# A change to a kernel

A Trainium2 kernel in raw Bass. Each change is traced through the code before it is run; then its result is given, and at the end why.

## The inputs

From the reference program:

~~~python
D_MODEL = 1024
BATCH = 1
SEQ = 128
DEPTH = 2
DEC_BATCH = 1
DEC_SEQ = 256
PAST_LEN = 128
GRID_W = 64
N_EVEN = (DEPTH + 1) // 2
N_ODD = DEPTH // 2
H_A = 4
DK_A = 128
DV_A = D_MODEL // 2 // H_A
F_A = H_A * DK_A
CHUNK = 64
H_B = 8
KV_B = 2
G_B = H_B // KV_B
HD_B = D_MODEL // 2 // H_B
WINDOW = 128
QBLK = 128
H_C = 8
HD_C = D_MODEL // (2 * H_C)
D_FF = 4 * D_MODEL
ROPE_BASE = 10000.0
EPS = 1e-6
D_MIX = D_MODEL
EVEN_SIZES = (F_A, F_A, F_A, H_A * DV_A, H_A * DV_A, H_B * HD_B, KV_B * HD_B, KV_B * HD_B)
EVEN_COLS = 3 * F_A + 2 * H_A * DV_A + (H_B + 2 * KV_B) * HD_B
ODD_W = H_C * 2 * HD_C
ODD_COLS = 3 * ODD_W
kernel_name = "hybrid_dit_hgrn2_swa_diffattn_step"
F32 = jnp.float32
_drawn_inputs = setup_inputs
def setup_inputs(seed: int = 0) -> dict:
    key = jax.random.key(seed)
    ks = jax.random.split(key, 27)
    D = D_MODEL
    def nrm(k, shape, scale=1.0):
        return scale * jax.random.normal(k, shape, F32)
    return {
        'x_prompt': nrm(ks[0], (BATCH, SEQ, D)),
        'x_sample': nrm(ks[1], (DEC_BATCH, DEC_SEQ, D)),
        'cache_k_swa': nrm(ks[2], (DEC_BATCH, N_EVEN, PAST_LEN, KV_B, HD_B)),
        'cache_v_swa': nrm(ks[3], (DEC_BATCH, N_EVEN, PAST_LEN, KV_B, HD_B)),
        'state_hgrn': nrm(ks[4], (DEC_BATCH, N_EVEN, 2, H_A, DK_A, DV_A), 0.5),
        'cache_k_diff': nrm(ks[5], (DEC_BATCH, N_ODD, PAST_LEN, H_C, 2, HD_C)),
        'cache_v_diff': nrm(ks[6], (DEC_BATCH, N_ODD, PAST_LEN, H_C, 2 * HD_C)),
        'c': nrm(ks[7], (DEC_BATCH, D)),
        'c_ctx': nrm(ks[8], (D,)),
        'norm_w': 1.0 + nrm(ks[9], (DEPTH, 2, D), 0.02),
        'w_ada': nrm(ks[10], (DEPTH, D, 6 * D), 0.5 * D ** -0.5),
        'b_ada': nrm(ks[11], (DEPTH, 6 * D), 0.01),
        'w_in_even': nrm(ks[12], (N_EVEN, D, EVEN_COLS), D ** -0.5),
        'w_out_even': nrm(ks[13], (N_EVEN, D_MIX, D), D_MIX ** -0.5),
        'hgrn_lb_logits': nrm(ks[14], (N_EVEN, 2, F_A), 0.5),
        'hgrn_norm_w': 1.0 + nrm(ks[15], (N_EVEN, DV_A), 0.02),
        'swa_qnorm_w': 1.0 + nrm(ks[16], (N_EVEN, HD_B), 0.02),
        'swa_knorm_w': 1.0 + nrm(ks[17], (N_EVEN, HD_B), 0.02),
        'swa_sink': nrm(ks[18], (N_EVEN, H_B), 0.5),
        'w_in_odd': nrm(ks[19], (N_ODD, D, ODD_COLS), D ** -0.5),
        'w_out_odd': nrm(ks[20], (N_ODD, ODD_W, D), ODD_W ** -0.5),
        'diff_qnorm_w': 1.0 + nrm(ks[21], (N_ODD, HD_C), 0.02),
        'diff_knorm_w': 1.0 + nrm(ks[22], (N_ODD, HD_C), 0.02),
        'diff_lambda_p': nrm(ks[23], (N_ODD, 4, HD_C), 0.1),
        'diff_subln_w': 1.0 + nrm(ks[24], (N_ODD, 2 * HD_C), 0.02),
        'w_mlp1': nrm(ks[25], (DEPTH, D, D_FF), D ** -0.5),
        'w_mlp2': nrm(ks[26], (DEPTH, D_FF, D), D_FF ** -0.5),
    }
def setup_inputs(seed=0):
    import zlib
    import numpy as np
    out = dict(_drawn_inputs(seed))
    spreads = {}
    factors = {'cache_k_swa': 5.718,
     'cache_v_swa': 4.376,
     'state_hgrn': 8.0,
     'hgrn_norm_w': 8.0,
     'swa_qnorm_w': 8.0,
     'swa_knorm_w': 2.908,
     'swa_sink': 8.0,
     'diff_qnorm_w': 8.0,
     'diff_knorm_w': 3.52,
     'diff_subln_w': 32.994,
     'cache_k_diff': 8.0,
     'cache_v_diff': 8.0}
    for name, (base, spread) in spreads.items():
        noise = np.random.default_rng([zlib.crc32(name.encode()), seed]).standard_normal(out[name].shape)
        drawn = base * np.exp(spread * noise) if base else spread * noise
        out[name] = jnp.asarray(drawn.astype(out[name].dtype))
    for name, factor in factors.items():
        out[name] = (out[name] * factor).astype(out[name].dtype)
    return out
~~~

## The kernel

This version passes the check below. Parts that the changes do not touch are left out, as marked.

~~~python
import math
from contextlib import ExitStack
import numpy as np
import concourse.bass as bass
from concourse import mybir
F32 = mybir.dt.float32
F32R = mybir.dt.float32r
BF16 = mybir.dt.bfloat16
U8 = mybir.dt.uint8
I32 = mybir.dt.int32
ALU = mybir.AluOpType
ACT = mybir.ActivationFunctionType
AX = mybir.AxisListType
P = 128
D = 1024
KT = D // P
NTOK = 384
# ... lines 18 to 20 left out
H_A, H_B, H_C, HD = 4, 8, 8, 64
# ... lines 22 to 28 left out
U_EVEN, U_OUT_E, U_MLP0, U_ODD, U_OUT_O, U_MLP1 = 0, 13, 17, 49, 61, 65
# ... lines 30 to 40 left out
POS = {item: n for n, item in enumerate(STREAM)}
N_HG = 2 * (LEVELS + 1)
N_SWA = 12
EVEN_SIDE = {(6, 1): ["hg0"], (7, 0): ["hg1"], (7, 1): ["hg2"], (8, 0): ["hg3"], (8, 1): ["hg4"],
# ... lines 45 to 54 stand in the diff
def psum_uses():
    sc, tb, ob = [], ["vecs0", "vecs1"], []
    sc.append("norm0")
    for k in range(KT):
        tb += [f"x{k}", f"ada{k}"]
        ob.append(f"ada{k}")
    def swa(s):
        if s >= 2:
            tb.extend([f"swaP{s - 2}.0", f"swaP{s - 2}.1"])
            ob.append(f"swaO{s - 2}")
# ... lines 65 to 102 left out
    def diff(s):
        if s >= 3 and s % 3 == 2:
            tb.append(f"dN{(s - 3) // 3}")
        if 2 <= s < N_DIFF + 2:
            tb.append(f"dP{s - 2}")
        if s < N_DIFF:
            sc.append(f"d{s}")
        if s >= 2 and (s - 2) % 3 == 2:
            ob.append(f"dO{(s - 2) // 3}")
    for u in range(13):
        for half in range(2):
# ... lines 114 to 121 left out
def odd_slots(u, half):
    if u == 12:
        return list(range(18, N_DIFF + 3)) if half == 0 else []
    j = u // 3
    return [] if j == 0 else [6 * (j - 1) + 2 * (u % 3) + half]
# ... lines 127 to 130 left out
SC_USE, TB_USE, OB_USE = psum_uses()
def followed_by_swa(jobs, n):
    return n + 1 < len(jobs) and jobs[n + 1].startswith("swa")
def step_backbone_kernel(nc, t):
    ctx = ExitStack()
    with ctx:
        def sb(name, shape, dt=F32):
            return ctx.enter_context(nc.sbuf_tensor(name, shape, dt))
        def sem(name):
            return ctx.enter_context(nc.semaphore(name))
        xT = sb("xT", [P, KT, NTOK])
        opH = sb("opH", [P, KT, NTOK], F32R)
        opL = sb("opL", [P, KT, NTOK], F32R)
# ... lines 144 to 192 left out
        (dqT, dkT, dv, dkc, dvc, draw, dsq, dout, DP, DW, DPT, doT, ropeO, lamp) = arena([
            ("dqT", [P, H_C, NTOK], F32),
            ("dkT", [P, H_C, 512], F32),
            ("dv", [P, TT, D], F32),
            ("dkc", [P, D], F32),
            ("dvc", [P, D], F32),
# ... lines 199 to 209 left out
        SC = ctx.enter_context(nc.psum_tensor("SC", [P, 1024], F32))
        TB = ctx.enter_context(nc.psum_tensor("TB", [P, 512], F32))
        OB = ctx.enter_context(nc.psum_tensor("OB", [P, 512], F32))
# ... lines 213 to 221 left out
        sinkb = small[:, 56:64]
        mx, negm, dsink = small[:, 64:66], small[:, 66:68], small[:, 68:70]
# ... lines 224 to 243 left out
        sc_full, sc_free = sem("sc_full"), sem("sc_free")
        tb_full, tb_free = sem("tb_full"), sem("tb_free")
        ob_full, ob_free = sem("ob_full"), sem("ob_free")
# ... lines 247 to 250 left out
        scaled_set, oph_set, op_set = sem("scaled_set"), sem("oph_set"), sem("op_set")
# ... lines 252 to 254 left out
        tile_arg, tile_exp, tile_mul, s0_set = (sem(n) for n in ("tile_arg", "tile_exp", "tile_mul", "s0_set"))
        rope_tab, ss_set, rs_set, xr_set, rope_set = (
            sem(n) for n in ("rope_tab", "ss_set", "rs_set", "xr_set", "rope_set"))
        negm_set, exp_set, p_set = sem("negm_set"), sem("exp_set"), sem("p_set")
        dnegm_set, dw_set, lamr_set, lam_exp = sem("dnegm_set"), sem("dw_set"), sem("lamr_set"), sem("lam_exp")
# ... lines 260 to 342 left out
        def _(pe):
# ... lines 344 to 349 left out
            def gemm_half(u, half, form, moving, ready=None, order=range(KT), g=0):
                mH, mL = moving
                s = u % 2
                if half == 0:
                    pe.wait_ge(w_split, u + 1 + 8 * g)
                    if u >= 2:
                        pe.wait_ge(g_free[s], u // 2 + 4 * g)
                mm = None
                for n in range(4 * half, 4 * half + 4):
                    k = order[n]
                    if ready is not None:
                        ready(n)
                    first, last = n == 0, n == KT - 1
                    passes = ((wH, mH), (wH, mL), (wL, mH))
                    if form == "fm":
                        for m in range(2):
                            for q, (w, a) in enumerate(passes):
                                mm = pe.matmul(G[:, s, 512 * m:512 * m + NTOK], w[:, s, k, P * m:P * m + P],
                                               a[:, k, :], start=first and q == 0, stop=last and q == 2)
                    else:
                        for tt in range(TT):
                            for q, (w, a) in enumerate(passes):
                                mm = pe.matmul(G[:, s, UC * tt:UC * tt + UC], a[:, k, P * tt:P * tt + P],
                                               w[:, s, k, :], start=first and q == 0 and tt != 1,
                                               stop=last and q == 2, skip_group_check=True)
                if half == 1:
                    mm.then_inc(gemm_done, 1)
# ... lines 377 to 421 left out
            def op_ready(n_before):
                return lambda n: pe.wait_ge(op_set, n_before + n + 1)
# ... lines 424 to 441 left out
            def swa(s):
                if s >= 2:
                    swa_turn(s - 2, 0)
                if s < N_SWA:
                    ti, pair = s // 4, s % 4
# ... lines 447 to 459 left out
                if s >= 2:
                    b = s - 2
                    swa_turn(b, 1)
                    ti, pair = b // 4, b % 4
# ... lines 464 to 525 left out
            for u in range(13):
                form = "tok" if u in Q_SWA + KV_SWA + V_A else "fm"
                for half in range(2):
                    gemm_half(u, half, form, (opH, opL), op_ready(0) if u == 0 else None)
                    if half == 0:
                        ada_mm(8 + u)
                    even_jobs(EVEN_SIDE.get((u, half), []))
                ada_turn(8 + u)
            def tail_ada(a):
                if a > TAIL_ADA:
# ... lines 536 to 544 stand in the diff
                return vtok[:, tt, P * h:P * h + P]
            def hg_norm(h):
                take("tb", f"hgN{h}")
                pe.wait_ge(ob_free, OB_USE[f"hgO{h}"] + 1)
                pe.matmul(TB[:, 0:NTOK], ones[:, :], nbuf[:, h % 2, :], start=True, stop=True).then_inc(tb_full, 1)
            S0s = X[:, 0, 0:8, 0:P]
            for h in range(H_A):
                take("ob", f"hgO{h}")
# ... lines 553 to 557 left out
                for tt, terms in enumerate(sums):
                    for n, (w, a) in enumerate(terms):
                        mm = pe.matmul(OB[:, P * tt:P * tt + P], w, a, start=n == 0, stop=n == len(terms) - 1,
                                       skip_group_check=True)
                mm.then_inc(ob_full, 1)
# ... lines 563 to 573 stand in the diff
            last_norm_sums(1)
            def mlp_group(base, g, n_op, finish=None):
                for i in range(8):
                    ready = None
                    if i == 0:
                        ready = op_ready(n_op)
                    if i == 4:
                        done = 16 if base == U_MLP1 else 0
# ... lines 582 to 590 stand in the diff
            last_norm_sums(2)
            def diff(s):
                if s >= 3 and s % 3 == 2:
                    h = (s - 3) // 3
                    take("tb", f"dN{h}")
                    pe.wait_ge(ob_free, OB_USE[f"dO{h}"] + 1)
                    pe.matmul(TB[:, 0:NTOK], ones[:, :], nbuf[:, h % 2, :], start=True,
                              stop=True).then_inc(tb_full, 1)
                if 2 <= s < N_DIFF + 2:
                    b = s - 2
                    lo, hi = keys_of(b % 3)
                    take("tb", f"dP{b}")
                    pe.wait_ge(dw_set, b + 1)
                    for kt in range((hi - lo) // P):
                        mm = turn(TB[:, P * kt:P * kt + P], DW[:, b % 2, P * kt:P * kt + P])
                    mm.then_inc(tb_full, 1)
                if s < N_DIFF:
                    h, ti = s // 3, s % 3
                    lo, hi = keys_of(ti)
                    take("sc", f"d{s}")
                    pe.wait_ge(tb_free, TB_USE[f"t{3 * (h // 2) + 1}.1"] + 1)
                    for c in range(2):
                        mm = pe.matmul(SC[:, 512 * c:512 * c + hi - lo], dqT[64 * c:64 * c + 64, h, P * ti:P * ti + P],
                                       dkT[64 * c:64 * c + 64, h, lo:hi], start=True, stop=True)
                    mm.then_inc(sc_full, 1)
                if 2 <= s < N_DIFF + 2:
                    b = s - 2
                    h, ti = b // 3, b % 3
                    if ti == 0:
                        take("ob", f"dO{h}")
                        pe.wait_ge(g_free[(U_ODD + 3 * (h // 2) + 2) % 2], (U_ODD + 3 * (h // 2) + 2) // 2 + 1)
                    pe.wait_ge(tb_free, TB_USE[f"dP{b}"] + 1)
                    vals = [dv[:, 0, P * h:P * h + P]] if ti == 0 else \
                        [dv[:, 1, P * h:P * h + P], dv[:, 2, P * h:P * h + P], dvc[:, P * h:P * h + P]]
                    for n, v in enumerate(vals):
                        mm = pe.matmul(OB[:, P * ti:P * ti + P], v, DPT[:, P * n:P * n + P], start=n == 0,
                                       stop=n == len(vals) - 1, skip_group_check=True)
                    if ti == 2:
                        mm.then_inc(ob_full, 1)
# ... lines 630 to 643 left out
            for u in range(12):
                for half in range(2):
                    gemm_half(U_ODD + u, half, "tok", (opH, opL), op_ready(3 * KT) if u == 0 else None)
                    turns(u, half)
                    for s in odd_slots(u, half):
                        diff(s)
                    if half == 0:
                        ada_mm(36 + u)
                    else:
                        ada_turn(36 + u)
# ... lines 654 to 662 stand in the diff
            last_norm_sums(3)
            with pe.Fori(0, 3) as g:
                mlp_group(U_MLP1, g, 5 * KT)
            def turn_y(k):
# ... lines 667 to 676 left out
        def _(act):
            steps = [0]
            def settle(ins):
                steps[0] += 1
                ins.then_inc(act_step, 1)
                act.wait_ge(act_step, steps[0])
            def full(buf, name):
                uses, filled = {"sc": (SC_USE, sc_full), "tb": (TB_USE, tb_full), "ob": (OB_USE, ob_full)}[buf]
                act.wait_ge(filled, uses[name] + 1)
# ... lines 686 to 689 left out
            def split_high(u, pos, g=0):
# ... lines 691 to 693 left out
                act.activation(wH[:, u % 2, :, :], raw[:, pos % RAW, :, :], ACT.Copy).then_inc(w_high, 1)
# ... lines 695 to 697 left out
            def ada_copy(a):
                if a < 36:
                    full("ob", f"ada{a}")
                    act.activation(adarow[:, :], OB[:, 0:UC], ACT.Copy).then_inc(ob_free, 1)
                else:
                    full("tb", f"adaM{a}")
                    act.activation(adarow[:, :], TB[:, 0:UC], ACT.Copy).then_inc(tb_free, 1)
# ... lines 705 to 712 left out
            def norm_rstd(n):
                full("sc", f"norm{n}")
                act.activation(rstd[:, :], SC[:, 0:NTOK], ACT.Ln, bias=epsc[:, :], scale=1.0 / D).then_inc(sc_free, 1)
                act.wait_ge(sc_free, SC_USE[f"norm{n}"] + 1)
                act.activation(rstd[:, :], rstd[:, :], ACT.Exp, scale=-0.5).then_inc(rstd_set, 1)
            def shift(n):
                part = SH1 if n % 2 == 0 else SH2
                for k in range(KT):
# ... lines 721 to 724 left out
                    ins.then_inc(oph_set, 1)
            act.preload_act_table_set("natural_log_exp_and_others")
            full("tb", "vecs0")
            act.activation(vecs[:, 0:P], TB[:, 0:P], ACT.Copy).then_inc(tb_free, 1)
            full("tb", "vecs1")
            act.activation(vecs[:, P:P + 26], TB[:, 0:26], ACT.Copy).then_inc(tb_free, 1)
            act.wait_ge(tb_free, 2)
            act.activation(sgt, vecs[:, P:P + 16], ACT.Exp, scale=-1.0).then_inc(cexp_set, 1)
            act.wait_ge(lbmax_sub, 1)
            act.activation(lb, lb, ACT.Exp).then_inc(cexp_set, 1)
            act.wait_ge(ones_set, 1)
            for k in range(KT):
                full("tb", f"x{k}")
                act.activation(xT[:, k, :], TB[:, 0:NTOK], ACT.Copy).then_inc(tb_free, 1)
# ... lines 739 to 746 left out
            def gates(u):
# ... lines 748 to 756 left out
                act.activation(E[:, i, 0:768], e, ACT.Exp, scale=-1.0).then_inc(sig_set, 1)
# ... lines 758 to 760 left out
            def silu_part(dst, u):
                settle(act.activation(dst.rearrange("p (m n) -> p m n", m=2), unit_out(u, "fm"), ACT.Exp, scale=-1.0))
                settle(act.activation(dst, dst, ACT.Ln, bias=ones[:, 0:1]))
                act.activation(dst, dst, ACT.Exp, scale=-1.0).then_inc(silu_sig, 1)
            def qk_rs(n_ss, count):
                act.wait_ge(ss_set, n_ss)
                settle(act.activation(rs[:, 0:count], ss[:, 0:count], ACT.Ln, bias=epsc[:, :], scale=1.0 / HD))
                act.activation(rs[:, 0:count], rs[:, 0:count], ACT.Exp, scale=-0.5).then_inc(rs_set, 1)
            def hg_exps(i):
                if i // 2 < LEVELS:
                    act.wait_ge(hg_arg, i + 1)
                    e = E[:, i % 2, :].rearrange("p (a b) -> p a b", a=2)[:, :, 0:768]
                    act.activation(e, e, ACT.Exp).then_inc(hg_exp, 1)
            def swa(s):
                if s >= 2:
                    b = s - 2
                    nk = P if b // 4 == 0 else NTOK
# ... lines 778 to 783 stand in the diff
                    for hh in range(2):
                        ins = act.activation(swa_probs(s)[:, hh, 0:nk], SC[:, 512 * hh:512 * hh + nk], ACT.Exp,
                                             bias=negm[:, hh:hh + 1], scale=HD ** -0.5,
# ... lines 787 to 796 stand in the diff
                Xf = X[:, 0, :, :].rearrange("p (h s) n -> p h s n", h=H_A)
# ... lines 798 to 807 stand in the diff
                full("sc", "att8")
                act.activation(kk[:, 0, 0:8, :].rearrange("p a b -> p (a b)"), SC[:, :], ACT.Copy).then_inc(sc_free, 1)
                for d, name in enumerate(("kf_turned", "kb_turned")):
                    full("tb", name)
                    act.activation(kk[:, 1, 4 * d:4 * d + 4, :].rearrange("p a b -> p (a b)"), TB[:, :],
                                   ACT.Copy).then_inc(tb_free, 1)
                for d, name in enumerate(("state_f", "state_b")):
                    full("ob", name)
                    act.activation(X[:, 1, 4 * d:4 * d + 4, 0:P], OB[:, :].rearrange("p (a b) -> p a b", a=4),
                                   ACT.Copy).then_inc(ob_free, 1)
                act.wait_ge(ob_free, OB_USE["state_b"] + 1)
                act.dma_start(t["new_state_hgrn"][0, 0].rearrange("d h k v -> k (d h) v"),
                              X[:, 1, 0:8, 0:P]).then_inc(out_dma, 16)
            def even_jobs(jobs):
                for n, name in enumerate(jobs):
# ... lines 823 to 829 left out
                    elif kind == "tq":
                        for j in range(4):
                            full("tb", f"tq{j}")
                            act.activation(qT[:, j, :], TB[:, 0:NTOK], ACT.Copy).then_inc(tb_free, 1)
                    elif kind == "tk":
                        full("tb", "tk")
                        act.activation(kT[:, :], TB[:, :], ACT.Copy).then_inc(tb_free, 1)
# ... lines 837 to 842 left out
            def head_read(name, dst, sq):
                full("ob", name)
                act.activation(dst, OB[:, 0:NTOK], ACT.Copy)
                act.activation(sq, OB[:, 0:NTOK], ACT.Square).then_inc(ob_free, 1)
            def head_rstd(name, n):
# ... lines 848 to 852 left out
                act.activation(rstd[:, :], rstd[:, :], ACT.Exp, scale=-0.5).then_inc(ro_rstd, 1)
            for u in range(13):
# ... lines 855 to 866 left out
                elif u in V_A:
                    i = u - V_A[0]
                    act.activation(vtok[:, :, UC * i:UC * i + UC], unit_out(u, "tok").rearrange("p (a b) -> p a b", a=TT),
                                   ACT.Copy).then_inc(g_free[u % 2], 1)
                elif u in Q_SWA:
                    act.activation(swa_sq(u), unit_out(u, "tok"), ACT.Square)
                    act.activation(swa_raw(u), unit_out(u, "tok"), ACT.Copy).then_inc(g_free[u % 2], 1)
                else:
# ... lines 875 to 877 left out
                    act.activation(PB[:, 0:NTOK].rearrange("p (a b) -> p a b", a=TT), g3[:, :, 0:P], ACT.Copy)
                    act.activation(vout[:, :, :], g3[:, :, P:UC], ACT.Copy).then_inc(g_free[u % 2], 1)
                even_jobs(EVEN_SIDE.get((u, 1), []))
                split(u + 2)
                if u in Q_SWA + KV_SWA:
                    qk_rs(u - Q_SWA[0] + 1, 12 if u in Q_SWA else 6)
                if u == 5:
                    hg_exps(0)
# ... lines 886 to 894 stand in the diff
                if h:
                    head_rstd(f"hgN{h - 1}", h - 1)
                if h < 3:
                    ada_copy(33 + h)
            for h in range(H_A):
                act.wait_ge(ro_set, h + 1)
                act.activation(opH[:, h, :], hq[:, 3 * h:3 * h + 3, :].rearrange("p a b -> p (a b)"),
                               ACT.Copy).then_inc(oph_set, 1)
# ... lines 903 to 909 left out
            def mlp_group(base, g, pos, n_hid, last, turned_out=None, finish=None):
                for i in range(8):
                    u = base + i
                    if i == 0:
# ... lines 914 to 920 stand in the diff
                            act.wait_ge(relu2_set, n_hid + i - 1 + 4 * g)
                        r = relu[:, u % 2, :]
                        act.activation(r.rearrange("p (m n) -> p m n", m=2),
                                       G[:, u % 2, :].rearrange("p (m n) -> p m n", m=2)[:, :, 0:NTOK],
                                       ACT.Relu).then_inc(g_free[u % 2], 1)
                        act.wait_ge(g_free[u % 2], (u // 2 + 1) + 4 * g)
                        act.activation(hidH[:, 2 * i:2 * i + 2, :].rearrange("p a b -> p (a b)"), r,
# ... lines 928 to 933 stand in the diff
            b0, b1 = POS["u", U_MLP0], POS["u", U_MLP1]
            with act.Fori(0, 3) as g:
                mlp_group(U_MLP0, g, b0, 0, False)
            mlp_group(U_MLP0 + 24, 0, b0 + 24, 12, False,
                      finish=lambda u, tile0: squares(2, u, tile0))
# ... lines 939 to 942 left out
            act.activation(lam2, lam2, ACT.Exp).then_inc(lam_exp, 1)
            def diff(s):
                if s >= 3 and s % 3 == 2:
                    h = (s - 3) // 3
                    head_rstd(f"dN{h}", H_A + h)
                if 2 <= s < N_DIFF + 2:
                    b = s - 2
                    nk = P if b % 3 == 0 else NTOK
                    full("tb", f"dP{b}")
                    act.activation(DPT[:, 0:nk], TB[:, 0:nk], ACT.Copy).then_inc(tb_free, 1)
                if s < N_DIFF:
                    nk = P if s % 3 == 0 else NTOK
                    act.wait_ge(dnegm_set, s + 1)
                    if s >= 2:
                        act.wait_ge(dw_set, s - 1)
                    for c in range(2):
                        ins = act.activation(DP[:, s % 2, c, 0:nk], SC[:, 512 * c:512 * c + nk], ACT.Exp,
                                             bias=negm[:, c:c + 1], scale=HD ** -0.5,
                                             accum_out=dssum[:, s % 2, c:c + 1])
                    ins.then_inc(sc_free, 1)
                if s >= 2 and (s - 2) % 3 == 2:
                    h = (s - 2) // 3
                    head_read(f"dO{h}", doT[:, h, :], nbuf[:, h % 2, :])
            def turned(u, half):
                for name in odd_turns(u, half):
                    full("tb", name)
                    if name.startswith("kc"):
                        n = int(name[2])
                        act.activation(dkT[:, 4 * n:4 * n + 4, NTOK:512], TB[:, :].rearrange("p (a b) -> p a b", a=4),
                                       ACT.Copy).then_inc(tb_free, 1)
                    else:
                        dst = (dqT, dkT)[(u - 2) % 3]
                        act.activation(dst[:, 2 * ((u - 2) // 3) + int(name[-1]), 0:NTOK], TB[:, 0:NTOK],
                                       ACT.Copy).then_inc(tb_free, 1)
            for u in range(12):
# ... lines 978 to 982 left out
                part, j = u % 3, u // 3
                if part < 2:
                    if j:
                        act.wait_ge(rope_set, 3 + 2 * j + part - 1)
                    act.activation(dsq[:, part, :], g, ACT.Square)
                    act.activation(draw[:, part, :], g, ACT.Copy).then_inc(g_free[(U_ODD + u) % 2], 1)
                else:
                    act.activation(dv[:, :, UC * j:UC * j + UC], g.rearrange("p (a b) -> p a b", a=TT),
                                   ACT.Copy).then_inc(g_free[(U_ODD + u) % 2], 1)
                turned(u, 1)
                for s in odd_slots(u, 1):
                    diff(s)
                split(U_ODD + u + 2)
                if part < 2:
                    qk_rs(3 + 2 * j + part + 1, 12)
# ... lines 998 to 1008 stand in the diff
                    split(U_OUT_O + u + 2)
                squares(3, U_OUT_O + u, 2 * u)
            norm_rstd(3)
            shift(3)
# ... lines 1013 to 1016 left out
            def copy_y(k):
                full("tb", f"y{k}")
                act.activation(yout[:, :, P * k:P * k + P], TB[:, 0:NTOK].rearrange("p (a b) -> p a b", a=TT),
                               ACT.Copy).then_inc(tb_free, 1)
# ... lines 1021 to 1024 left out
        def _(dve):
            steps = [0]
            def settle(ins):
                steps[0] += 1
                ins.then_inc(dve_step, 1)
                dve.wait_ge(dve_step, steps[0])
            def full(buf, name):
                uses, filled = {"sc": (SC_USE, sc_full), "tb": (TB_USE, tb_full)}[buf]
                dve.wait_ge(filled, uses[name] + 1)
            def split_low(u, g=0, pos=None):
                pos = POS["u", u] if pos is None else pos
                dve.wait_ge(w_high, u + 1 + 8 * g)
                dve.tensor_tensor(wL[:, u % 2, :, :], raw[:, pos % RAW, :, :], wH[:, u % 2, :, :].bitcast(F32),
                                  ALU.subtract).then_inc(w_split, 1)
            def ada(a):
# ... lines 1040 to 1044 left out
                dve.tensor_reduce(adat, src, AX.X, ALU.add).then_inc(tb_free, 1)
# ... lines 1046 to 1048 left out
            def scales(n, n_mods):
                dve.wait_ge(mods_set, n_mods)
                part = SC1 if n % 2 == 0 else SC2
                sc = mods[:, n // 2, KT * part:KT * part + KT, :]
                w = normw[:, n, :].rearrange("p (t o) -> p t o", o=1).broadcast_to([P, KT, 2])
                settle(dve.scalar_tensor_tensor(scale1[:, n, :, :], sc, 1.0, w, ALU.add, ALU.mult))
            def modulate(n, n_op):
                part = SH1 if n % 2 == 0 else SH2
                spans = ((0, P), (P, NTOK))
                dve.wait_ge(rstd_set, n + 1)
                for k in range(KT + 1):
                    if k < KT:
                        if k >= 2:
                            dve.wait_ge(op_set, n_op + k - 1)
                        for c, (a, b) in enumerate(spans):
                            ins = dve.scalar_tensor_tensor(nbuf[:, k % 2, a:b], xT[:, k, a:b],
                                                           scale1[:, n, k, c:c + 1], rstd[:, a:b], ALU.mult, ALU.mult)
                        ins.then_inc(scaled_set, 1)
                    if k:
                        q = k - 1
                        dve.wait_ge(oph_set, n_op + q + 1)
                        dve.wait_ge(scaled_set, KT * n + q + 1)
                        for c, (a, b) in enumerate(spans):
                            ins = dve.scalar_tensor_tensor(opL[:, q, a:b], nbuf[:, q % 2, a:b],
# ... lines 1073 to 1075 left out
            def residual(u, gate, layer, tile0, g=0):
                dve.wait_ge(gemm_done, u + 1 + 8 * g)
                for m in range(2):
                    k = tile0 + m
                    for c, (a, b) in enumerate(((0, P), (P, NTOK))):
                        ins = dve.scalar_tensor_tensor(xT[:, k, a:b], G[:, u % 2, 512 * m + a:512 * m + b],
# ... lines 1082 to 1119 left out
            def silu_mul(dst, u, n, scale):
# ... lines 1121 to 1123 left out
                dve.scalar_tensor_tensor(d, g, scale, d, ALU.mult, ALU.mult).then_inc(g_free[u % 2], 1)
            def qk_norm(sq, u, count):
                dve.wait_ge(g_free[u % 2], u // 2 + 1)
                dve.tensor_reduce(ss[:, 0:count], sq.rearrange("p (a b) -> p a b", b=HD), AX.X, ALU.add).then_inc(ss_set, 1)
            def qk_scale(raw3, n, count):
                dve.wait_ge(rs_set, n)
                x3 = raw3.rearrange("p (a b) -> p a b", b=HD)
                dve.tensor_tensor(x3, x3, rs[:, 0:count].rearrange("p (a o) -> p a o", o=1).broadcast_to([P, count, HD]),
                                  ALU.mult).then_inc(xr_set, 1)
            def hg_muls(i):
# ... lines 1134 to 1147 left out
                dve.tensor_tensor(q, q, hq[:, 6 * grp:6 * grp + 6, :].rearrange("p a b -> p (a b)"), ALU.mult)
                ek = E[:, grp, 1024:1792].rearrange("p (c h j) -> p c h j", h=2, j=hf)
                for d in range(2):
                    src = kk[:, d, 6 * grp:6 * grp + 6, :].rearrange("p a (c h j) -> p (a c) h j", h=2, j=hf)
                    ins = dve.tensor_tensor(ek[:, :, d, :], ek[:, :, d, :], src[:, :, d, :], ALU.mult)
                ins.then_inc(hg_mul, 1)
            def hg_pick(i):
                grp, lev = i % 2, i // 2
                full("sc", f"hg{i}")
                dve.copy_predicated(att[:, 6 * grp:6 * grp + 6, :],
# ... lines 1158 to 1174 stand in the diff
                    dve.wait_ge(exp_set, s)
                    if b >= 2:
                        dve.wait_ge(tb_full, TB_USE[f"swaP{b - 2}.1"] + 1)
                    settle(dve.tensor_tensor(den, ssum[:, b % 2, :], esink[:, b % 2, :], ALU.add))
                    settle(dve.reciprocal(rden[:, b % 2, :], den))
                    for hh in range(2):
# ... lines 1181 to 1193 stand in the diff
            def even_jobs(jobs):
                for n, name in enumerate(jobs):
                    kind, i = job(name)
                    if kind == "hg":
# ... lines 1198 to 1200 left out
                    elif kind == "swa":
                        swa(i)
# ... lines 1203 to 1206 left out
            def low_part(k, src, n_oph):
                dve.wait_ge(oph_set, n_oph)
                dve.tensor_tensor(opL[:, k, :], src, opH[:, k, :].bitcast(F32), ALU.subtract).then_inc(op_set, 1)
            for u in range(13):
# ... lines 1211 to 1226 left out
                if u in Q_SWA + KV_SWA:
                    count = 12 if u in Q_SWA else 6
                    qk_scale(swa_raw(u)[:, 0:HD * count], u - 5, count)
                if u == 5:
                    hg_muls(0)
            for n, name in enumerate(EVEN_TAIL):
# ... lines 1233 to 1240 stand in the diff
                    dve.scalar_tensor_tensor(x, x, w, rstd[:, :], ALU.mult, ALU.mult).then_inc(ro_set, 1)
                else:
                    settle(dve.scalar_tensor_tensor(x, x, w, rstd[:, :], ALU.mult, ALU.mult))
                    dve.tensor_tensor(x, x, gate, ALU.mult).then_inc(ro_set, 1)
# ... lines 1245 to 1260 left out
            def mlp_group(layer, base, g, pos, n_hid, last):
                for i in range(8):
# ... lines 1263 to 1265 left out
                    if i < 4:
                        dve.wait_ge(relu2_set, n_hid + i + 1 + 4 * g)
                        dve.wait_ge(relu_sq, n_hid + i + 1 + 4 * g)
                        dve.tensor_tensor(hidL[:, 2 * i:2 * i + 2, :].rearrange("p a b -> p (a b)"), relu2[:, u % 2, :],
                                          hidH[:, 2 * i:2 * i + 2, :].rearrange("p a b -> p (a b)").bitcast(F32),
                                          ALU.subtract).then_inc(hid_set, 1)
# ... lines 1272 to 1283 left out
            dve.wait_ge(odd_in, 16 * 3)
            for n in range(2):
                settle(dve.tensor_tensor(lamp[:, 2 * n, :], lamp[:, 2 * n, :], lamp[:, 2 * n + 1, :], ALU.mult))
            dve.tensor_reduce(lam2, lamp[:, 0:4:2, :], AX.X, ALU.add).then_inc(lamr_set, 1)
# ... lines 1288 to 1300 stand in the diff
                    dve.wait_ge(sc_free, SC_USE[f"d{b}"] + 1)
                    if b >= 2:
                        dve.wait_ge(tb_full, TB_USE[f"dP{b - 2}"] + 1)
                    dp, dw, r = DP[:, b % 2, :, 0:nk], DW[:, b % 2, 0:nk], drden[:, b % 2, :]
                    settle(dve.reciprocal(r, dssum[:, b % 2, :]))
                    settle(dve.tensor_tensor(r[:, 1:2], r[:, 1:2], lam, ALU.mult))
# ... lines 1307 to 1312 stand in the diff
            for u in range(12):
                part, j = u % 3, u // 3
                for s in odd_slots(u, 0):
                    diff(s)
                if part < 2:
                    qk_norm(dsq[:, part, :], U_ODD + u, 12)
                else:
                    dve.wait_ge(g_free[(U_ODD + u) % 2], (U_ODD + u) // 2 + 1)
                for s in odd_slots(u, 1):
                    diff(s)
                ada(36 + u)
                split_low(U_ODD + u + 2)
# ... lines 1325 to 1332 stand in the diff
                if u < 3:
                    split_low(U_OUT_O + u + 2)
            scales(3, 48)
            modulate(3, 5 * KT)
# ... lines 1337 to 1340 left out
        def _(pool):
            steps = [0]
            def settle(ins):
                steps[0] += 1
                ins.then_inc(pool_step, 1)
                pool.wait_ge(pool_step, steps[0])
# ... lines 1347 to 1350 left out
            def tables(dst, w0):
                for n in range(2):
                    for cs in range(2):
                        w = wrow[:, w0 + n:w0 + n + 1, :].broadcast_to([P, 2, HD])
                        ins = pool.tensor_tensor(dst[:, n, cs, :, :], trig[:, cs, :, :], w, ALU.mult)
# ... lines 1356 to 1359 left out
            def keys(u):
                d, i = u // 2, u % 2
                pool.wait_ge(f_set, u + 1)
                pool.tensor_scalar(kk[:, d, 6 * i:6 * i + 6, :].rearrange("p a b -> p (a b)"), E[:, i, 0:768], -1.0, 1.0,
                                   ALU.mult, ALU.add).then_inc(k_set, 1)
            def hg_args(i):
# ... lines 1366 to 1371 left out
                if i >= 2:
                    pool.wait_ge(sc_full, SC_USE[f"hg{i - 2}"] + 1)
# ... lines 1374 to 1385 left out
                pool.tensor_tensor(k[:, :, :, 1, :], halves(1, 0)[:, :, :, 1, :], mid(1),
                                   ALU.subtract).then_inc(hg_arg, 1)
            def rope(x, tmp, tab, w, out, heads):
# ... lines 1389 to 1393 left out
                for tt in range(2):
                    for o in range(2):
                        ins = pool.tensor_tensor(out[:, 1 + tt, :, o::2], out[:, 1 + tt, :, o::2],
                                                 tmp[:, tt, :, 1 - o::2], ALU.add)
                return ins
            def even_unit_rope(u):
# ... lines 1400 to 1402 left out
                x = swa_raw(u)[:, 0:3 * HD * heads].rearrange("p (t h d) -> p t h d", t=TT, d=HD)
                tmp = swa_sq(u)[:, 0:2 * HD * heads].rearrange("p (t h d) -> p t h d", t=2, d=HD)
                if u in Q_SWA:
                    out = qout[:, :, :].rearrange("p t (h o d) -> p t h o d", o=2, d=HD)[:, :, :, n, :]
                else:
                    out = kout[:, :, :].rearrange("p t (h d) -> p t h d", d=HD)
# ... lines 1409 to 1415 stand in the diff
                ins.then_inc(s0_set, 1)
            def tile_args():
                pool.wait_ge(sc_full, SC_USE["hg15"] + 1)
                Xf = X[:, 0, :, :].rearrange("p (h s) n -> p h s n", h=H_A)
                Xb = X[:, 1, :, :].rearrange("p (h s) n -> p h s n", h=H_A)
                qb = E[:, 0, 1024:2048].rearrange("p (h s n) -> p h s n", h=H_A, s=2)
                kf = E[:, 1, 0:1024].rearrange("p (h s n) -> p h s n", h=H_A, s=2)
                pool.tensor_tensor(qb, Xb[:, :, 1:3, P:P + 1].broadcast_to([P, H_A, 2, P]), Xb[:, :, 1:3, 0:P], ALU.subtract)
                pool.tensor_tensor(kf, Xf[:, :, 0:2, P:P + 1].broadcast_to([P, H_A, 2, P]), Xf[:, :, 0:2, 1:129],
                                   ALU.subtract).then_inc(tile_arg, 1)
# ... lines 1426 to 1451 left out
            def relu_squares(base, g, n_hid):
                for i in range(4):
# ... lines 1454 to 1457 left out
                    pool.tensor_tensor(relu2[:, u % 2, :], relu[:, u % 2, :], relu[:, u % 2, :],
                                       ALU.mult).then_inc(relu2_set, 1)
# ... lines 1460 to 1462 left out
            for j in range(4):
                for part in range(2):
                    pool.wait_ge(xr_set, 3 + 2 * j + part + 1)
                    if j:
                        pool.wait_ge(tb_full, TB_USE[f"t{3 * (j - 1) + part}.1"] + 1)
# ... lines 1468 to 1472 left out
                    rope(x, tmp, ropeO[:, part], wrow[:, 2 + part:3 + part, :], out, 4).then_inc(rope_set, 1)
# ... lines 1474 to 1490 left out
def shape_constants():
# ... lines 1492 to 1504 left out
    half = HD // 2
# ... lines 1506 to 1530 left out
~~~

## The check

Each version is built for the chip and then run in the instruction-level simulator with its race detector on. The run must end, and the outputs must be finite and agree with the reference within bounds. A version can fail by a data race, a semaphore race, a deadlock, NaN or inf, wrong values, a read of memory that it has not written, or a refusal by the build. The simulator fills memory that was never written with NaN and refuses most reads of bytes that still belong to an earlier tile.

## Change 1, to the kernel above

~~~diff
--- before.py
+++ after.py
@@ -45,10 +45,11 @@
              (9, 0): ["hg5", "tq"]}
 for _n in range(7):
     EVEN_SIDE[((19 + _n) // 2, (19 + _n) % 2)] = ["tk"] * (_n == 0) + [f"hg{6 + _n}", f"swa{_n}"]
-EVEN_TAIL = ["swa7", "hg13", "swa8", "hg14", "swa9", "hg15", "swa10", "swa11", "pre", "swa12", "swa13", "tile"]
+EVEN_TAIL = ["swa7", "hg13", "swa8", "hg14", "swa9", "hg15", "swa10", "swa11", "swa12", "swa13", "pre", "tile"]
 TAIL_ADA = 21
 EVEN_JOBS = [j for n in range(2 * 13) for j in EVEN_SIDE.get((n // 2, n % 2), [])] + EVEN_TAIL
 N_DIFF = 3 * H_C
+ODD_OUT_SLOTS = [20, 23]
 def job(name):
     kind = name.rstrip("0123456789")
     return kind, int(name[len(kind):] or 0)
@@ -536,9 +537,14 @@
                     ada_turn(a - 1)
                 if a < 36:
                     ada_mm(a)
+            SWA_FIRST = [4, 5, 6, 7, 0, 1, 2, 3]
+            def out_half(u, half):
+                gemm_half(u, half, "fm", (opH, opL), op_ready(KT) if u == 13 else None, SWA_FIRST)
             for n, name in enumerate(EVEN_TAIL):
                 even_jobs([name])
                 tail_ada(TAIL_ADA + n)
+                if name == "pre":
+                    out_half(13, 0)
             pe.wait_ge(sc_free, SC_USE["att8"] + 1)
             pe.wait_ge(s0_set, 1)
             def v_of(tt, h):
@@ -563,11 +569,13 @@
                 if h:
                     hg_norm(h - 1)
                 tail_ada(33 + h)
+                if h == 2:
+                    out_half(14, 0)
             hg_norm(H_A - 1)
-            SWA_FIRST = [4, 5, 6, 7, 0, 1, 2, 3]
             for u in range(13, 17):
                 for half in range(2):
-                    gemm_half(u, half, "fm", (opH, opL), op_ready(KT) if u == 13 else None, SWA_FIRST)
+                    if half == 1 or u > 14:
+                        out_half(u, half)
                     if half == 0 and u > 13:
                         norm_sum(1, 2 * (u - 14))
                         norm_sum(1, 2 * (u - 14) + 1)
@@ -582,9 +590,8 @@
                         ready = lambda n: pe.wait_ge(hid_set, done + 4 * g + n // 2 + 1) if n % 2 == 0 else None
                     for half in range(2):
                         gemm_half(base + i, half, "fm", (opH, opL) if i < 4 else (hidH, hidL), ready, g=g)
-                        if finish is not None and half == 0 and i > 4:
-                            finish(2 * (i - 5))
-                            finish(2 * (i - 5) + 1)
+                        if finish is not None and i > 4:
+                            finish(2 * (i - 5) + half)
             with pe.Fori(0, 3) as g:
                 mlp_group(U_MLP0, g, 2 * KT)
             mlp_group(U_MLP0, 3, 2 * KT, lambda k: norm_sum(2, k))
@@ -654,9 +661,13 @@
             turns(12, 0)
             for s in odd_slots(12, 0):
                 diff(s)
+                if s in ODD_OUT_SLOTS:
+                    u = ODD_OUT_SLOTS.index(s)
+                    gemm_half(U_OUT_O + u, 0, "fm", (opH, opL), op_ready(4 * KT) if u == 0 else None)
             for u in range(4):
                 for half in range(2):
-                    gemm_half(U_OUT_O + u, half, "fm", (opH, opL), op_ready(4 * KT) if u == 0 else None)
+                    if half == 1 or u > 1:
+                        gemm_half(U_OUT_O + u, half, "fm", (opH, opL), op_ready(4 * KT) if u == 0 else None)
                     if u and half == 0:
                         norm_sum(3, 2 * u - 2)
                         norm_sum(3, 2 * u - 1)
@@ -778,6 +789,8 @@
                     for hh in range(2):
                         full("tb", f"swaP{b}.{hh}")
                         act.activation(PT[:, NTOK * hh:NTOK * hh + nk], TB[:, 0:nk], ACT.Copy).then_inc(tb_free, 1)
+                    full("ob", f"swaO{b}")
+                    act.activation(obuf[:, b % 4, P * (b // 4):P * (b // 4) + P], OB[:, 0:P], ACT.Copy).then_inc(ob_free, 1)
                 if s < N_SWA:
                     nk = P if s // 4 == 0 else NTOK
                     act.wait_ge(negm_set, s + 1)
@@ -787,10 +800,6 @@
                                              accum_out=ssum[:, s % 2, hh:hh + 1])
                     ins.then_inc(sc_free, 1)
                     act.activation(esink[:, s % 2, :], dsink, ACT.Exp).then_inc(exp_set, 1)
-                if s >= 2:
-                    b = s - 2
-                    full("ob", f"swaO{b}")
-                    act.activation(obuf[:, b % 4, P * (b // 4):P * (b // 4) + P], OB[:, 0:P], ACT.Copy).then_inc(ob_free, 1)
             def tile_exps():
                 act.wait_ge(tile_arg, 1)
                 full("sc", "hg15")
@@ -798,10 +807,10 @@
                 Xb = X[:, 1, :, :].rearrange("p (h s) n -> p h s n", h=H_A)
                 def part(e, n):
                     return E[:, e, 1024 * n:1024 * n + 1024].rearrange("p (h s n) -> p h s n", h=H_A, s=2)
-                act.activation(part(0, 0), Xf[:, :, 1:3, 1:129], ACT.Exp)
-                act.activation(part(0, 1), part(0, 1), ACT.Exp)
-                act.activation(part(1, 0), part(1, 0), ACT.Exp)
-                act.activation(part(1, 1), Xb[:, :, 0:3:2, 0:P], ACT.Exp)
+                act.activation(part(0, 0), Xf[:, :, 1:3, 1:129], ACT.Exp).then_inc(tile_exp, 1)
+                act.activation(part(0, 1), part(0, 1), ACT.Exp).then_inc(tile_exp, 1)
+                act.activation(part(1, 0), part(1, 0), ACT.Exp).then_inc(tile_exp, 1)
+                act.activation(part(1, 1), Xb[:, :, 0:3:2, 0:P], ACT.Exp).then_inc(tile_exp, 1)
                 act.activation(tot[:, 0, :], Xf[:, :, 1, P], ACT.Exp)
                 act.activation(tot[:, 1, :], Xb[:, :, 2, P], ACT.Exp).then_inc(tile_exp, 1)
             def tile():
@@ -886,9 +895,10 @@
             for n, name in enumerate(EVEN_TAIL):
                 even_jobs([name])
                 ada_copy(TAIL_ADA + n)
-            act.wait_ge(ob_free, OB_USE[f"swaO{N_SWA - 1}"] + 1)
-            for n in range(4):
-                act.activation(opH[:, 4 + n, :], obuf[:, n, :], ACT.Copy).then_inc(oph_set, 1)
+                if name == "swa13":
+                    act.wait_ge(ob_free, OB_USE[f"swaO{N_SWA - 1}"] + 1)
+                    for k in range(4):
+                        act.activation(opH[:, 4 + k, :], obuf[:, k, :], ACT.Copy).then_inc(oph_set, 1)
             for h in range(H_A + 1):
                 if h < H_A:
                     head_read(f"hgO{h}", hq[:, 3 * h:3 * h + 3, :].rearrange("p a b -> p (a b)"), nbuf[:, h % 2, :])
@@ -914,7 +924,6 @@
                         split_high(u + 1, pos + 1, g)
                     if turned_out is not None and i > 4:
                         turned_out(2 * (i - 5))
-                        turned_out(2 * (i - 5) + 1)
                     if i < 4:
                         act.wait_ge(gemm_done, u + 1 + 8 * g)
                         if i >= 2:
@@ -928,6 +937,8 @@
                                        ACT.Square).then_inc(relu_sq, 1)
                     if i <= 5 or (i == 6 and not last):
                         split_high(u + 2, pos + i + 2, g)
+                    if turned_out is not None and i > 4:
+                        turned_out(2 * (i - 5) + 1)
                     if finish is not None and i >= 4:
                         finish(u, 2 * (i - 4))
             act.wait_ge(out_dma, 16 * 3)
@@ -998,11 +1009,15 @@
             turned(12, 0)
             act.wait_ge(g_free[(U_ODD + 11) % 2], (U_ODD + 11) // 2 + 1)
             act.dma_start(t["new_v_diff"][0, 0].rearrange("s h e -> s (h e)"), dv[:, 0, :]).then_inc(out_dma, 16)
-            for s in odd_slots(12, 0):
-                diff(s)
-            for h in range(H_C):
+            def head_high(h):
                 act.wait_ge(ro_set, H_A + h + 1)
                 act.activation(opH[:, h, :], doT[:, h, :], ACT.Copy).then_inc(oph_set, 1)
+            for s in odd_slots(12, 0):
+                if s in range(19, 23):
+                    head_high(s - 19)
+                diff(s)
+            for h in range(4, H_C):
+                head_high(h)
             for u in range(4):
                 act.wait_ge(gemm_done, U_OUT_O + u + 1)
                 if u < 3:
@@ -1158,17 +1173,6 @@
                                     masks[:, lev:lev + 1, :].broadcast_to([P, 6, P]),
                                     SC[:, 0:768].rearrange("p (a b) -> p a b", a=6)).then_inc(sc_free, 1)
             def swa(s):
-                if s < N_SWA:
-                    ti, pair = s // 4, s % 4
-                    nk = P if ti == 0 else NTOK
-                    sk = sinkb[:, 2 * pair:2 * pair + 2]
-                    full("sc", f"swa{s}")
-                    settle(dve.tensor_reduce(mx, SC[:, :].rearrange("p (a b) -> p a b", a=2)[:, :, 0:nk], AX.X, ALU.max))
-                    settle(dve.scalar_tensor_tensor(mx, mx, HD ** -0.5, sk, ALU.mult, ALU.max))
-                    if s:
-                        dve.wait_ge(exp_set, s)
-                    dve.tensor_tensor(dsink, sk, mx, ALU.subtract)
-                    dve.tensor_scalar(negm, mx, -1.0, None, ALU.mult).then_inc(negm_set, 1)
                 if 1 <= s < N_SWA + 1:
                     b = s - 1
                     nk = P if b // 4 == 0 else NTOK
@@ -1181,13 +1185,24 @@
                         p = swa_probs(b)[:, hh, 0:nk]
                         ins = dve.tensor_scalar(p, p, rden[:, b % 2, hh:hh + 1], None, ALU.mult)
                     ins.then_inc(p_set, 1)
+                if s < N_SWA:
+                    ti, pair = s // 4, s % 4
+                    nk = P if ti == 0 else NTOK
+                    sk = sinkb[:, 2 * pair:2 * pair + 2]
+                    full("sc", f"swa{s}")
+                    settle(dve.tensor_reduce(mx, SC[:, :].rearrange("p (a b) -> p a b", a=2)[:, :, 0:nk], AX.X, ALU.max))
+                    settle(dve.scalar_tensor_tensor(mx, mx, HD ** -0.5, sk, ALU.mult, ALU.max))
+                    if s:
+                        dve.wait_ge(exp_set, s)
+                    dve.tensor_tensor(dsink, sk, mx, ALU.subtract)
+                    dve.tensor_scalar(negm, mx, -1.0, None, ALU.mult).then_inc(negm_set, 1)
             def tile():
-                dve.wait_ge(tile_exp, 1)
                 q4 = hq[:, :, :].rearrange("p (h s) n -> p h s n", h=H_A)
                 kf = kk[:, 0, :, :].rearrange("p (h s) n -> p h s n", h=H_A)
                 kb = kk[:, 1, :, :].rearrange("p (h s) n -> p h s n", h=H_A)
                 for e, n, src in ((0, 0, q4[:, :, 1:3, :]), (0, 1, q4[:, :, 1:3, :]),
                                   (1, 0, kf[:, :, 0:2, :]), (1, 1, kb[:, :, 0:3:2, :])):
+                    dve.wait_ge(tile_exp, 2 * e + n + 1)
                     x = E[:, e, 1024 * n:1024 * n + 1024].rearrange("p (h s n) -> p h s n", h=H_A, s=2)
                     ins = dve.tensor_tensor(x, x, src, ALU.mult)
                 ins.then_inc(tile_mul, 1)
@@ -1233,8 +1248,9 @@
                 even_jobs([name])
                 if n:
                     ada(TAIL_ADA + n - 1)
-            for n in range(4):
-                low_part(4 + n, obuf[:, n, :], KT + n + 1)
+                if name == "swa13":
+                    for k in range(4):
+                        low_part(4 + k, obuf[:, k, :], KT + k + 1)
             def head_scale(n, x, w, gate):
                 dve.wait_ge(ro_rstd, n + 1)
                 if gate is None:
@@ -1288,13 +1304,6 @@
             dve.wait_ge(lam_exp, 1)
             settle(dve.scalar_tensor_tensor(lam, lam2[:, 1:2], LAM_INIT, lam2[:, 0:1], ALU.subtract, ALU.subtract))
             def diff(s):
-                if s < N_DIFF:
-                    nk = P if s % 3 == 0 else NTOK
-                    full("sc", f"d{s}")
-                    settle(dve.tensor_reduce(mx, SC[:, :].rearrange("p (a b) -> p a b", a=2)[:, :, 0:nk], AX.X, ALU.max))
-                    if s:
-                        dve.wait_ge(sc_free, SC_USE[f"d{s - 1}"] + 1)
-                    dve.tensor_scalar(negm, mx, -HD ** -0.5, None, ALU.mult).then_inc(dnegm_set, 1)
                 if 1 <= s < N_DIFF + 1:
                     b = s - 1
                     nk = P if b % 3 == 0 else NTOK
@@ -1307,6 +1316,13 @@
                     settle(dve.tensor_scalar(dw, dp[:, 1, :], r[:, 1:2], None, ALU.mult))
                     dve.scalar_tensor_tensor(dw, dp[:, 0, :], r[:, 0:1], dw, ALU.mult,
                                              ALU.add).then_inc(dw_set, 1)
+                if s < N_DIFF:
+                    nk = P if s % 3 == 0 else NTOK
+                    full("sc", f"d{s}")
+                    settle(dve.tensor_reduce(mx, SC[:, :].rearrange("p (a b) -> p a b", a=2)[:, :, 0:nk], AX.X, ALU.max))
+                    if s:
+                        dve.wait_ge(sc_free, SC_USE[f"d{s - 1}"] + 1)
+                    dve.tensor_scalar(negm, mx, -HD ** -0.5, None, ALU.mult).then_inc(dnegm_set, 1)
                 if s >= 3 and s % 3 == 2:
                     h = (s - 3) // 3
                     head_scale(H_A + h, doT[:, h, :], subs, None)
@@ -1325,8 +1341,10 @@
                 if part < 2:
                     qk_scale(draw[:, part, :], 3 + 2 * j + part + 1, 12)
             for s in odd_slots(12, 0):
+                if s in range(19, 23):
+                    low_part(s - 19, doT[:, s - 19, :], 4 * KT + s - 18)
                 diff(s)
-            for h in range(H_C):
+            for h in range(4, H_C):
                 low_part(h, doT[:, h, :], 4 * KT + h + 1)
             for u in range(4):
                 residual(U_OUT_O + u, G1, 1, 2 * u)
@@ -1409,7 +1427,7 @@
                 qk = 0 if u in Q_SWA else 1
                 rope(x, tmp, ropeE[:, qk], wrow[:, qk:qk + 1, :], out, heads).then_inc(rope_set, 1)
             def states():
-                pool.wait_ge(tile_exp, 1)
+                pool.wait_ge(tile_exp, 5)
                 for d in range(2):
                     w = tot[:, d, :].rearrange("p (h o) -> p h o", o=1).broadcast_to([P, H_A, P])
                     ins = pool.tensor_tensor(X[:, 0, 4 * d:4 * d + 4, 0:P], S0[:, d, :, :], w, ALU.mult)
~~~

### Trace

1. The diff, hunk by hunk:
 - `EVEN_TAIL`: "pre" moves behind "swa13". `ODD_OUT_SLOTS = [20, 23]` is new.
 - PE even tail: `out_half(13, 0)` after "pre" and `out_half(14, 0)` at h == 2. Both write G and wait on w_split, g_free and op_set.
 - PE mlp: `finish` runs once per half (SC or TB).
 - PE odd tail: `gemm_half(U_OUT_O + u, 0, ...)` after `diff(20)` and `diff(23)`; the later loop skips those halves.
 - ACT `swa`: the swaO read (OB to obuf) moves before the exps.
 - ACT `tile_exps`: five increments of tile_exp instead of one.
 - ACT tail: obuf to opH[4..7] right after "swa13".
 - ACT mlp: the second `turned_out` moves behind `split_high(u + 2)`.
 - ACT odd tail: `head_high(0..3)` before `diff(19..22)`, and 4..7 after the loop.
 - DVE `swa`: normalising block before the max block. `tile` waits tile_exp 1..4.
 - DVE tail: `low_part(4 + k)` after "swa13".
 - DVE `diff`: weight block before the max block. Odd tail: `low_part(0..3)` before `diff(19..22)`, and 4..7 after the loop.
 - Pool `states` waits tile_exp 5.

2. "pre" position. The list still has 12 names, so `TAIL_ADA + n` runs 21..32 as before. "pre" is n = 10 and "swa13" n = 9. `EVEN_JOBS` is built from the same list. The `psum_uses` lines for the tail are left out, and so is PE's `even_jobs`.

3. `out_half(13, 0)`. Slot s = 1; waits are w_split 14 and g_free[1] >= 6. Units 1, 3, 5, 7, 9 and 11 give six frees. `SWA_FIRST` makes n = 0..3 read k = 4..7, under `op_ready(KT)`: op_set 9..12. DVE makes these with four `low_part` calls after swa13 and `ada(29)`. The turn behind `ada(29)` is in PE's `tail_ada(30)`, before "pre". Can PE block its own supplier here? ACT needs only swaO11 freed, which it does itself in swa13. No cycle arises.

4. opH[4..7] and opL[4..7] are overwritten earlier than before. Unit 12's matmuls read them. TensorE runs MATMULs in program order, per the Trainium skill's TensorE page, and swaO11 follows unit 12. ACT has passed `full("ob", "swaO11")`, and DVE follows through oph_set, so old reads are complete.

5. `out_half(14, 0)`: slot 0, w_split 15, g_free[0] >= 7 (units 0, 2, ..., 12 are seven). The ACT loop's `split(u + 2)` at u = 12 reaches 14; the DVE line is left out. It reads k = 4..7, already set. Units 13 and 14 are open together, but in slots 1 and 0. Each m has its own 512-float bank, so no start flag clears another group. At the loop, u = 13 half 1 issues before u = 14 half 1, keeping gemm_done in order.

6. ACT `swa`: could waiting on swaO{s-2} before the exps of s block PE? PE issues turn 0, scores s, turn 1, then swaO{s-2}. Scores s need SC freed by the exps of s-1 or an hg pick, both earlier. The second turn needs tb_free from the copies just before. swaO comes without the exps of s.

7. DVE `swa`: block b = s-1 now runs first and waits exp_set s, that is, the exps of s-1. Those need negm_set s, given in step s-1. dsink and negm are then overwritten after that same exp_set value. ssum[s % 2] is rewritten by ACT only after negm_set s+1, later than DVE's use for b = s-2. This closes.

8. tile_exp: DVE waits 2e+n+1 = 1, 2, 3, 4 in ACT's order (0,0), (0,1), (1,0), (1,1). ScalarE is a strict FIFO and only it increments in the printed lines. The four E regions are disjoint. Pool's write of X[:, 0] waits 5, after the last reads of Xf and Xb. This closes.

9. mlp with `finish` per half. For i = 5 PE calls finish(0) after half 0, then gemm_done, then finish(1). In the last MLP, y1 needs tb_free from `turned_out(0)`, which ACT does before `split_high(u + 2)`. The split's gemm_done, if awaited, comes before finish(1). At i = 6 the weights were split by ACT at i = 4. Indices still cover 0..5. The body of `last_norm_sums` is left out, but its range is not altered.

10. DVE `diff` reorder. Block b = s-1 waits `sc_free` of d{s-1}, which ACT's exps give after dnegm_set s, incremented in DVE step s-1. drden, DP and DW keep their parity. No wait in it looks forward. It closes.

11. Odd tail, op_set base. norm0 gives 8, the even output 16, norm1 24, norm2 32, matching `op_ready(KT)`, `(2 * KT)` (from `mlp_group(U_MLP0, g, 2 * KT)`) and `(3 * KT)`. Thus op_set is 32 when the odd output begins, and each `low_part` adds one.

12. PE after `diff(20)`: `gemm_half(U_OUT_O + 0, 0, "fm", (opH, opL), op_ready(4 * KT) ...)`. Half 0 covers n = 0..3, and `pe.wait_ge(op_set, n_before + n + 1)` asks for 33, 34, 35, 36. The last is made by `low_part(3, ...)`. When does DVE reach that? In its loop `if s in range(19, 23): low_part(s - 19, ...)` precedes `diff(s)`: head 0 at s = 19, 1 at 20, 2 at 21, 3 at 22. So `low_part(3)` stands after DVE `diff(21)`.

13. DVE `diff(21)`: 21 < N_DIFF = 24, so it runs `full("sc", "d21")`, that is sc_full >= SC_USE["d21"] + 1. The increment for d21 is PE's `mm.then_inc(sc_full, 1)` in PE `diff(21)`. PE issues that only after the gemm half behind `diff(20)`. PE queues its matmuls and waits in program order, so the blocked wait for 36 stops d21.

14. Can anything else lift op_set to 36 or sc_full to the d21 count? ACT's `head_high(3)` also stands at s = 22, behind ACT `diff(21)`, which waits `dnegm_set, 22`, set by DVE `diff(21)` after that `full`. PE fills SC in the use order, and in `psum_uses` `diff` appends d21 after d20 with nothing of the odd tail between. So the ring is: PE waits op_set 36, DVE waits sc_full of d21, ACT waits tb_full of dP19, also from PE `diff(21)`. Heads 0..2 do arrive: DVE `diff(20)` needs only d20, already issued, so PE passes n = 0, 1 and 2 and stops at n = 3.

15. The second slot, after `diff(23)`, would find heads 0..3 done by then, since DVE passes s = 22 before d23. It is harmless but never reached. `head_high(h)` for 0..3 reads doT heads scaled long before, guarded by `ro_set`; opH was last read by unit 60, before diff(18) on PE.

16. Weighing. The even-tail changes, the swa reorders, tile_exp counts and mlp changes close on the printed lines. The odd output's first half sits one slot pair too early: it needs head 3's operand, placed behind diff(21), while diff(21) needs PE. This ring does not depend on timing. The forecast is a hang in the odd tail, with no earlier race found.

Verdict before the run: it deadlocks (chance of passing: 3 in 100).

### Result

The version deadlocked.

~~~text
DeadlockException: Deadlock detected!
simulate(): machine quiescent with 20 timeline(s) still parked — deadlock:
  Core 0: DVE waits for PE, PE waits for DVE.
  The program has branches, so an instruction said to be still to come may never run.
  Core 0: DVE is stuck at I-8667 (TensorReduce, kernel.py:1322): sc_full (Sem116) is 53 and must be >= 54. PE I-4779 (Matmult, kernel.py:620) would add 1, but 
~~~

## Trying a fix

Steps 12 to 14 found this ring: DVE's TensorReduce waits for Sem116 `sc_full` at 54, holding 53; the missing increment is PE's Matmult for d21. The printed message is cut. PE must issue `diff(21)` first, so `ODD_OUT_SLOTS` alone needs moving.

~~~diff
--- before.py
+++ after.py
@@ -50,5 +50,5 @@
 EVEN_JOBS = [j for n in range(2 * 13) for j in EVEN_SIDE.get((n // 2, n % 2), [])] + EVEN_TAIL
 N_DIFF = 3 * H_C
-ODD_OUT_SLOTS = [20, 23]
+ODD_OUT_SLOTS = [21, 23]
 def job(name):
     kind = name.rstrip("0123456789")
~~~

With d21 issued before the half, DVE can finish `diff(21)` and ACT can take `dP19` and the d21 exps; `head_high(3)` and `low_part(3)` then lift op_set to 36 without d22. Unit 61 still finds its slot freed by unit 59, and unit 62 keeps its place after `diff(23)`. The remaining risk is a fault that the hang hid, in the odd output or the last MLP's `turned_out` order, whose partly left-out lines appear to close. Chance of passing: 91 in 100.

The patched version passed the check.

The pass confirms that with d21 issued first the odd tail runs to its end; the patched version was not run on a chip. The patch cures the fault and places the first half of unit 61 one `diff` step later. "PE must issue `diff(21)` first" is too strong: `head_high(3)` and `low_part(3)` could precede `diff(21)` on ACT and DVE instead. The forecast's MLP claim guessed at left-out lines.

## Why change 1 failed

The rule, from the code, is that each engine's stream blocks at its waits in order, so a wait placed ahead of an engine's own later supplies can close a ring. Before the change, PE's loop had issued every score before the odd output's first half waited on op_set. The Trainium skill's hang page names unsatisfiable semaphore waits as a hang cause; a chip would hang too (not run).

The trace in hindsight. The forecast was right, and by the real cause. Steps 12 to 14 decided it. The message confirms the PE and DVE sides; the ACT side rests on the code.

Step 16 is false in "one slot pair too early": one slot is the distance, as the patched version shows. Step 1 is false in saying that both early halves of the even output wait on op_set: `op_ready(KT) if u == 13 else None` gives `out_half(14, 0)` no such wait, and it relies on the waits that unit 13's half made earlier on PE. Two uses of "only" leave out a wait. In step 3, `ada_copy(30)` stands before the wait for swaO11 in ACT's stream. In step 14, DVE `diff(20)` also waits for `ro_rstd` in `head_scale`. PE issues `ada_mm(30)` and the dN5 sums before the half concerned, so both conclusions hold.

Steps 2, 5, 6 and 9 rested partly on left-out lines, as did the claim in step 14 that the odd tail puts nothing between d20 and d21. The patched version keeps the even-tail, swa, tile_exp and MLP changes and passes, which settles those doubts for the simulator only.

To carry over. When a wait is moved earlier in an engine's stream, or its supply later, find for each awaited count the place of its increment in the producer's stream, and check that nothing before that increment needs, directly or through another engine, an instruction that the consumer issues only after the wait.
